# A change to a kernel

A Trainium2 kernel in Tile. Each change is traced through the code before it is run; then its result is given, and at the end why.

## The inputs

From the reference program:

~~~python
D_MODEL = 1024
BATCH = 1
SEQ = 512
DEPTH = 1
POOL_WINDOWS = (2, 4, 8, 16)
POOL_GROUPS = 4
POOL_W = D_MODEL // 2
POOL_GC = POOL_W // POOL_GROUPS
HEAD_DIM = 64
B_HEADS = 8
B_W = B_HEADS * HEAD_DIM
IDX_HEADS = 8
IDX_DIM = 32
DSA_TOPK = 256
C_HEADS = 8
C_KV_GROUPS = 2
C_W = C_HEADS * HEAD_DIM
KVW = C_KV_GROUPS * HEAD_DIM
CMP_LEN = 32
CMP_STRIDE = 16
SLC_LEN = 64
SLC_N = 16
WIN = 512
FORCE_BONUS = 1e4
N_BRANCH = 3
QBLK = 128
LN_EPS = 1e-5
NEG = -1e30
ALPHA = (2 * DEPTH) ** 0.25
BETA = (8 * DEPTH) ** -0.25
IN_WIDTHS = (POOL_W, POOL_W,
             B_W, HEAD_DIM, HEAD_DIM, B_W,
             IDX_HEADS * IDX_DIM, IDX_DIM, IDX_HEADS,
             C_W, KVW, KVW, KVW, KVW, KVW, KVW,
             C_HEADS * 3, C_W,
             N_BRANCH * D_MODEL)
N_IN = sum(IN_WIDTHS)
kernel_name = "hybrid_pool_dsa_nsa_deepnorm"
_drawn_inputs = setup_inputs
def setup_inputs(seed: int = 0) -> dict:
    key = jax.random.key(seed)
    ks = jax.random.split(key, 19)
    nrm = lambda k, shape, s: jax.random.normal(k, shape, jnp.float32) * s
    L, D = DEPTH, D_MODEL
    return {
        "x": nrm(ks[0], (BATCH, SEQ, D), 1.0),
        "w_in": nrm(ks[1], (L, D, N_IN), D ** -0.5),
        "b_in": nrm(ks[2], (L, N_IN), 0.02),
        "pool_w": nrm(ks[3], (L, POOL_GROUPS, POOL_GC, POOL_GC), POOL_GC ** -0.5),
        "pool_b": nrm(ks[4], (L, POOL_GROUPS, POOL_GC), 0.02),
        "pool_scale": 1.0 + nrm(ks[5], (L, POOL_W), 0.02),
        "cmp_pos_k": nrm(ks[6], (L, CMP_LEN, HEAD_DIM), 0.1),
        "cmp_pos_v": nrm(ks[7], (L, CMP_LEN, HEAD_DIM), 0.1),
        "cmp_w1_k": nrm(ks[8], (L, CMP_LEN * HEAD_DIM, HEAD_DIM), (CMP_LEN * HEAD_DIM) ** -0.5),
        "cmp_w2_k": nrm(ks[9], (L, HEAD_DIM, HEAD_DIM), HEAD_DIM ** -0.5),
        "cmp_w1_v": nrm(ks[10], (L, CMP_LEN * HEAD_DIM, HEAD_DIM), (CMP_LEN * HEAD_DIM) ** -0.5),
        "cmp_w2_v": nrm(ks[11], (L, HEAD_DIM, HEAD_DIM), HEAD_DIM ** -0.5),
        "w_proj_a": nrm(ks[12], (L, POOL_W, D), POOL_W ** -0.5 * BETA),
        "w_proj_b": nrm(ks[13], (L, B_W, D), B_W ** -0.5 * BETA),
        "w_proj_c": nrm(ks[14], (L, C_W, D), C_W ** -0.5 * BETA),
        "w_o": nrm(ks[15], (L, D, D), D ** -0.5 * BETA),
        "ln_g": 1.0 + nrm(ks[16], (L, D), 0.02),
        "ln_b": nrm(ks[17], (L, D), 0.02),
    }
def setup_inputs(seed=0):
    import zlib
    import numpy as np
    out = dict(_drawn_inputs(seed))
    spreads = {}
    factors = {'b_in': 8.0,
     'pool_b': 8.0,
     'pool_scale': 8.0,
     'cmp_pos_k': 8.0,
     'cmp_pos_v': 8.0,
     'cmp_w1_k': 8.0,
     'cmp_w2_k': 8.0,
     'cmp_w1_v': 4.354,
     'cmp_w2_v': 4.023,
     'w_proj_b': 3.043,
     'w_proj_c': 2.923,
     'ln_g': 2.86,
     'ln_b': 2.874}
    for name, (base, spread) in spreads.items():
        noise = np.random.default_rng([zlib.crc32(name.encode()), seed]).standard_normal(out[name].shape)
        drawn = base * np.exp(spread * noise) if base else spread * noise
        out[name] = __import__('jax').numpy.asarray(drawn.astype(out[name].dtype))
    for name, factor in factors.items():
        out[name] = (out[name] * factor).astype(out[name].dtype)
    return out
~~~

## The kernel

This version passes the check below. Parts that the changes do not touch are left out, as marked.

~~~python
from contextlib import ExitStack
import concourse.bass as bass
import concourse.tile as tile
from concourse import mybir
from concourse._compat import with_exitstack
F32 = mybir.dt.float32
F32R = mybir.dt.float32r
BF = mybir.dt.bfloat16
F16 = mybir.dt.float16
AF = mybir.ActivationFunctionType
OP = mybir.AluOpType
AX = mybir.AxisListType
PSUM = bass.MemoryType.PSUM
S = 512
D = 1024
NT = S // 128
KT = D // 128
NEG = -1e30
MARK = -3e38
PSC = 2.0 ** 14
ALPHA = 2.0 ** 0.25
NV = 352
I_IQ, I_KK, I_CQ, I_KC, I_VC, I_CZ, I_BQ, I_BZ, I_AX, I_AZ, I_G = (
    1, 3, 5, 9, 10, 11, 15, 19, 23, 27, 31)
NTILES = I_G + 24
EARLY = (0, I_KK)
@with_exitstack
def trunk(ctx, tc, a, out, dbg=None):
    nc = tc.nc
    dbg = dbg or (lambda *_: None)
    cp = ctx.enter_context(tc.tile_pool(name="cp", bufs=1))
    bp = ctx.enter_context(tc.tile_pool(name="bp", bufs=1))
    sp = ctx.enter_context(tc.tile_pool(name="sp", bufs=2))
    pd = ctx.enter_context(tc.tile_pool(name="pd", bufs=2, space=PSUM))
    pm = ctx.enter_context(tc.tile_pool(name="pm", bufs=1, space=PSUM))
    pq = ctx.enter_context(tc.tile_pool(name="pq", bufs=3, space=PSUM))
    pv = ctx.enter_context(tc.tile_pool(name="pv", bufs=2, space=PSUM))
    BUFS = {"x": 8, "wst": 2, "wh": 2, "wl": 2, "s": 3, "p": 2, "pt": 2, "q": 4, "k": 5, "z": 2, "y": 8, "b": 6}
    def big(tag, name, dt=F32, shape=(128, 2, 512)):
        return bp.tile(list(shape), dt, tag=tag, name=name, bufs=BUFS[tag])
# ... lines 41 to 44 left out
    def qps(name):
        return pq.tile([128, 512], F32, tag="pq", name=name)
    def mps(name):
        return pm.tile([128, 512], F32, tag="pm", name=name)
    def f(ap):
        return ap.bitcast(F32)
    def split(h, l, src):
        nc.scalar.activation(h, src, AF.Copy)
        nc.vector.tensor_sub(l, src, f(h))
    def mm3(ps, wh, wl, rh, rl, start, stop):
        nc.tensor.matmul(ps, wh, rh, start=start, stop=False)
        nc.tensor.matmul(ps, wh, rl, start=False, stop=False)
        nc.tensor.matmul(ps, wl, rh, start=False, stop=stop)
    def const(name):
        t = cp.tile(list(a[name].shape), F32, name=name)
        nc.sync.dma_start(t, a[name])
        return t
    POOL = [False]
    def load_w(src, n, tag="w"):
        st = big("wst", f"{tag}_st", F32, (128, 1024))
        h = big("wh", f"{tag}_h", F32R, (128, 1024))
        l = big("wl", f"{tag}_l", F32R, (128, 1024))
        with tc.high_priority():
            nc.sync.dma_start(st[:, :n], src)
            nc.scalar.activation(h[:, :n], st[:, :n], AF.Copy)
            eng = nc.gpsimd if POOL[0] else nc.vector
            eng.tensor_sub(l[:, :n], st[:, :n], f(h[:, :n]))
# ... lines 72 to 75 left out
    def load_x(k):
        st = big("b", "xst", F32, (128, 512))
        nc.sync.dma_start(st, a["xT"][:, k, :])
        split(xh[k // 2][:, k % 2, :], xl[k // 2][:, k % 2, :], st)
    def load_early(i, c, n):
        if c == 0:
            early[i] = [big(t, f"w{i}{t}", d, (128, 1024)) for t, d in (("wst", F32), ("wh", F32R), ("wl", F32R))]
        s = slice(c * 1024 // n, (c + 1) * 1024 // n)
        st, h, l = early[i]
        nc.sync.dma_start(st[:, s], a["wt"][i][:, s])
        split(h[:, s], l[:, s], st[:, s])
    with tc.high_priority():
        for k in range(KT):
            load_x(k)
            if k < 4:
                load_early(EARLY[k // 2], k % 2, 2)
    def X(part, k, s0=0, s1=S):
        return (xh, xl)[part][k // 2][:, k % 2, s0:s1]
    bias = const("bias")
    bhalf = cp.tile([128, NTILES], F32, name="bhalf")
    nc.vector.tensor_scalar(bhalf, bias, 0.5, None, op0=OP.mult)
    def dense(i, m=128, s0=0):
        wh, wl = early[i][1:] if i in early else load_w(a["wt"][i], 1024, f"w{i}")
        ps = dps(f"d{i}")
        n = S - s0
# ... lines 101 to 106 stand in the diff
    def lo(dst, src, b, h):
        nc.vector.scalar_tensor_tensor(dst, src, b, f(h), op0=OP.add, op1=OP.subtract)
    LOW, UPP = slice(0, 64), slice(64, 128)
    def keystack(name, ps, b, r):
        o = LOW if r == UPP else UPP
        kk = big("k", name, F32R)
        hi(kk[r, 0], ps[r], b[r])
        hi(kk[o, 0], ps[r], b[r])
        lo(kk[r, 1], ps[r], b[r], kk[r, 0])
# ... lines 116 to 125 stand in the diff
            lo(q[o, hh], ps[r], b[r], q[r, hh])
        return q
    VH = cp.tile([128, NT, 320], F16, name="vh")
    VL = cp.tile([128, NT, 320], F16, name="vl")
    IW = cp.tile([128, NT, 8], F32, name="iw")
    GS = cp.tile([128, NT, 24], F32, name="gs")
    vscale = cp.tile([128, 1], F32, name="vscale")
    yscale = cp.tile([128, 1], F32, name="yscale")
    ident = cp.tile([128, 128], F32, name="ident")
    def values():
        nc.sync.dma_start(ident, a["ident"])
        bve = big("b", "bve", F32, (128, NV))
        nc.sync.dma_start(bve, bass.AP(tensor=a["bve"].tensor, offset=a["bve"].offset, ap=[[0, 128], [1, NV]]))
        wv = []
        for c in range(4):
            st = big("wst", f"wvst{c}", F32, (128, 2, NV))
            h = big("y", f"wvh{c}", F32R, (128, 2, NV))
            l = big("y", f"wvl{c}", F32R, (128, 2, NV))
            with tc.high_priority():
                nc.sync.dma_start(st, a["wve"][:, 2 * c:2 * c + 2, :])
                split(h, l, st)
# ... lines 147 to 160 stand in the diff
        e2 = sm("ve2", 1, 1)
        nc.vector.tensor_reduce(e2, vm, AX.X, OP.max)
        nc.vector.tensor_scalar(e2, e2, 2.0 ** -100, None, op0=OP.max)
        eb = sp.tile([128, 1], mybir.dt.uint32, name="eb", bufs=1)
        nc.vector.tensor_scalar(eb, e2.bitcast(mybir.dt.uint32), 0x7F800000, None, op0=OP.bitwise_and)
        nc.vector.reciprocal(vscale, eb.bitcast(F32))
        nc.vector.tensor_scalar(vscale, vscale, 2.0 ** 13, None, op0=OP.mult)
        nc.vector.tensor_scalar(yscale, eb.bitcast(F32), 2.0 ** -14 / PSC, None, op0=OP.mult)
        for i in range(2):
            t, v = slice(2 * i, 2 * i + 2), vv[i]
            nc.scalar.activation(VH[:, t], v[:, :, :320], AF.Copy, scale=vscale)
            nc.vector.scalar_tensor_tensor(VL[:, t], v[:, :, :320], vscale, VH[:, t], op0=OP.mult, op1=OP.subtract)
            nc.vector.tensor_scalar(IW[:, t], v[:, :, 320:328], 8 ** -0.5 * 32 ** -0.5, None, op0=OP.mult)
            nc.scalar.activation(GS[:, t], v[:, :, 328:352], AF.Tanh, scale=0.5)
        nc.vector.tensor_scalar(GS, GS, 1.0, PSC * 0.5, op0=OP.add, op1=OP.mult)
# ... lines 176 to 189 stand in the diff
            q = q2[:, hh % 2, :384]
            r = [slice(32 * (hh ^ z), 32 * (hh ^ z) + 32) for z in range(4)]
            l, o = (r[2], r[3]) if hh % 2 == 0 else (r[3], r[2])
            nc.gpsimd.memset(f(q[o]), 0.0)
            hi(q[r[0]], ps[r[0]], b[r[0]])
            if hh % 2:
                hi(q[r[1]], ps[r[0]], b[r[0]])
            else:
                nc.vector.tensor_scalar(q[r[1]], ps[r[0]], b[r[0]], None, op0=OP.add)
            lo(q[l], ps[r[0]], b[r[0]], q[r[0]])
            QI.append(q)
    def index_scores(j):
        n = (j + 1) * 128
        acc = cp.tile([128, n], F32, name=f"acc{j}")
        for h in range(8):
            ps = qps(f"is{j}{h}")[:, :n]
            nc.tensor.matmul(ps, QI[h][:, (j - 1) * 128:j * 128], KI[:, :n], start=True, stop=True)
            rel = big("b", "rel", F32, (128, 512))[:, :n]
            nc.scalar.activation(rel, ps, AF.Relu)
            if h == 0:
# ... lines 210 to 215 stand in the diff
        negm[j] = acc
    def topk_round(j):
        m8 = sm("m8", 8, 6)
        nc.vector.max(m8, negm[j])
        nc.vector.match_replace(negm[j], m8, negm[j], MARK)
    def topk_end(j):
        nc.vector.tensor_scalar(negm[j], negm[j], MARK, NEG, op0=OP.not_equal, op1=OP.mult)
        dbg(f"negm{j}", negm[j])
# ... lines 224 to 240 stand in the diff
            for hf in range(2):
                nc.vector.scalar_tensor_tensor(
                    bk[64 * hf:64 * hf + 64, g],
                    ps[r, 16 * hf:16 * hf + 496].rearrange("p (n l) -> p n l", l=16), b[r],
                    pos[r, None, 16 * hf:16 * hf + 16].to_broadcast([64, 31, 16]),
                    op0=OP.add, op1=OP.add)
# ... lines 247 to 255 stand in the diff
        nc.vector.memset(z, 0.0)
        for g in range(2):
            c = slice(31 * g, 31 * g + 31)
            nc.vector.scalar_tensor_tensor(z[:, g, :, :31], th[:, None, c].to_broadcast([64, 4, 31]), 1.0,
                                           ps[:, None, c].to_broadcast([64, 4, 31]), op0=OP.add, op1=OP.mult)
# ... lines 261 to 283 stand in the diff
            if p < 2:
                nc.vector.tensor_sub(v32, v32, v1)
# ... lines 286 to 303 stand in the diff
                h = u * nh + i
                ps = qps("qk" + nm)[:, :n]
# ... lines 306 to 312 stand in the diff
                nc.scalar.activation(s[:, i], s[:, i], AF.Exp, scale=0.125, bias=nb[:, i:i + 1],
                                     accum_out=den[:, i:i + 1])
            r = sm("r", 4)
            nc.vector.reciprocal(r[:, :nh], den[:, :nh])
            if gate is None:
                nc.vector.tensor_scalar(r[:, :nh], r[:, :nh], PSC, None, op0=OP.mult)
            else:
                nc.vector.tensor_mul(r[:, :nh], r[:, :nh], gate[:, u * nh:(u + 1) * nh])
# ... lines 321 to 344 stand in the diff
                nc.tensor.matmul(ps[:, j, h, :], q, KCL[:, g, :], start=False, stop=True)
        s = big("b", "cs", F32, (128, 4, 4, 32))
        for j in range(NT):
            nc.vector.tensor_add(s[:, j], ps[:, j], mcmp[:, j, None, :].to_broadcast([128, 4, 32]))
        sv = s.rearrange("p j h n -> p (j h) n")
        mx, den, r = sm("cmx", 16, 1), sm("cden", 16, 1), sm("cr", 16, 1)
        nc.vector.tensor_reduce(mx, sv, AX.X, OP.max)
        nc.vector.tensor_sub(sv, sv, mx[:, :, None].to_broadcast([128, 16, 32]))
        nc.scalar.activation(sv, sv, AF.Exp, scale=0.125)
        nc.vector.tensor_reduce(den, sv, AX.X, OP.add)
        nc.vector.reciprocal(r, den)
        rv = r.rearrange("p (j h) -> p j h", h=4)
        nc.vector.tensor_mul(rv, rv, GS[:, :, 12 * g:12 * g + 12:3])
        nc.vector.tensor_scalar(rv[:, 0], rv[:, 0], rowv, None, op0=OP.mult)
        nc.vector.tensor_mul(sv, sv, r[:, :, None].to_broadcast([128, 16, 32]))
        p = big("b", "cpp", F16, (128, 2, 512))
        s2 = s.rearrange("p j h n -> p (j h n)")
        nc.scalar.activation(p[:, 0], s2, AF.Copy)
        nc.vector.tensor_sub(p[:, 1], s2, p[:, 0])
        pt = sp.tile([128, 8, 128], F16, name="cpt", bufs=1)
        nc.sync.dma_start_transpose(pt, p.rearrange("p z n -> p (z n)"))
        return pt
    def cmp_av(acc, j, g, pt):
        for e in range(2):
            for z, vp in ((0, 0), (0, 1), (0, 2), (1, 0), (1, 1)):
                nc.tensor.matmul(acc[:, e, :], VC[vp][:, g, 2 * e:2 * e + 2, :].rearrange("p a d -> p (a d)"),
                                 pt[:, 4 * z + j, :], start=False, stop=False, skip_group_check=True)
    def finish(acc, j, Z, y):
        c = slice(j * 128, j * 128 + 128)
        nc.vector.scalar_tensor_tensor(y[:, :, c], acc, yscale, Z[:, :, c], op0=OP.mult, op1=OP.mult)
    def psum_acc(name):
        return pv.tile([128, 2, 128], F32, tag="pv", name=name)
    YA = []
    PL = {}
    def pool_setup():
        plw = big("b", "plw", F32, (128, 4, 128))
        nc.sync.dma_start(plw, a["pool_w"])
        pl = big("k", "plhl", F32R, (128, 2, 4, 128))
        split(pl[:, 0], pl[:, 1], plw)
        PL["w"] = pl
        for n in ("pool_b", "pool_scale", "rcnt"):
# ... lines 386 to 392 stand in the diff
        for i in range(g + 1):
            nxt = big("b", "xs", F32, (128, 512))
            sft = 1 << i
            nc.gpsimd.tensor_add(nxt[:, sft:], cur[:, sft:], cur[:, :S - sft])
            nc.gpsimd.tensor_copy(nxt[:, :sft], cur[:, :sft])
            cur = nxt
        e = sm("pe", 16, 1)
        nc.vector.tensor_mul(e[:, :w - 1], cur[:, :w - 1], PL["rcnt"][:, :w - 1])
        nc.vector.tensor_sub(e[:, :w - 1], e[:, :w - 1], x0[:, :w - 1])
        nc.vector.scalar_tensor_tensor(x0, cur, 1.0 / w, x0, op0=OP.mult, op1=OP.subtract)
        nc.vector.tensor_copy(x0[:, :w - 1], e[:, :w - 1])
# ... lines 404 to 410 stand in the diff
        ph, pl = big("b", "ph", F32R, (128, 512)), big("b", "pl", F32R, (128, 512))
# ... lines 412 to 417 stand in the diff
            YA.append((big(t, f"yah{g}", F32R), big(t, f"yal{g}", F32R)))
        split(YA[g // 2][0][:, g % 2], YA[g // 2][1][:, g % 2], z)
        dbg(f"ya{g}", z)
# ... lines 421 to 427 stand in the diff
    def branch_d(d, br, Y, t, dst):
        wh, wl = load_w(a["wp"][br, d], 512, f"wp{br}")
        ps = dps("pp")
        for e in range(4):
# ... lines 432 to 530 stand in the diff
        YS[br] = []
        for g in range(2):
            h, l = big(t, f"yh{br}{g}", F32R), big(t, f"yl{br}{g}", F32R)
            split(h, l, src[g])
            YS[br].append((h, l))
# ... lines 536 to 545 stand in the diff
    lng, lnb = big("y", "lng", F32, (128, 1024)), big("y", "lnb", F32, (128, 1024))
    for t_, nme in ((lng, "ln_g"), (lnb, "ln_b")):
        nc.sync.dma_start(t_, bass.AP(tensor=a[nme].tensor, offset=a[nme].offset, ap=[[0, 128], [1, D]]))
    Zt = [big(t, f"z{i}", F32, (128, 1024)) for i, t in enumerate("szzy")]
    for t in range(NT):
        nc.sync.dma_start(Zt[t], a["x"][t * 128:(t + 1) * 128, :])
        nc.gpsimd.tensor_scalar(Zt[t], Zt[t], ALPHA, 1.0, op0=OP.mult, op1=OP.mult)
# ... lines 553 to 560 stand in the diff
            WO.append((h, l))
        for t in range(NT):
            ps = dps("wo")
            c = slice(t * 128, (t + 1) * 128)
            for k in range(KT):
                wh, wl = WO[k // 2]
                mm3(ps, MH[k // 4][:, k % 4, c], ML[k // 2][:, k % 2, c], wh[:, k % 2], wl[:, k % 2],
                    k == 0, k == KT - 1)
            z = Zt[t][:, hf * 512:(hf + 1) * 512]
            nc.vector.scalar_tensor_tensor(z, ps, 0.5, z, op0=OP.mult, op1=OP.add)
            if hf == 0:
                continue
            z = Zt[t]
            st = sm("bst", 12)
            for q in range(2):
                nc.vector.bn_stats(st[:, 6 * q:6 * q + 6], z[:, 512 * q:512 * q + 512])
            mv, ve, y, e = sm("mv", 2), sm("ve", 1), sm("rs", 1), sm("nw", 1)
            nc.vector.bn_aggr(mv, st)
            nc.vector.tensor_scalar(ve, mv[:, 1:2], 1e-5, None, op0=OP.add)
            nc.scalar.activation(y, ve, AF.Sqrt)
            nc.vector.reciprocal(y, y)
            nc.vector.tensor_mul(e, y, y)
            nc.vector.tensor_mul(e, e, ve)
            nc.vector.tensor_scalar(e, e, -0.5, 1.5, op0=OP.mult, op1=OP.add)
            nc.vector.tensor_mul(y, y, e)
            for q in range(2):
                c = slice(512 * q, 512 * q + 512)
                nc.vector.scalar_tensor_tensor(z[:, c], z[:, c], mv[:, 0:1], lng[:, c], op0=OP.subtract, op1=OP.mult)
            for q in range(2):
                c = slice(512 * q, 512 * q + 512)
                nc.vector.scalar_tensor_tensor(z[:, c], z[:, c], y, lnb[:, c], op0=OP.mult, op1=OP.add)
                nc.sync.dma_start(out[t * 128:(t + 1) * 128, c], z[:, c])
def layout(v):
    import numpy as np
    v = {k: np.asarray(x) for k, x in v.items()}
# ... lines 596 to 603 left out
    tiles = [np.concatenate([col["b_k"], col["i_k"], col["i_k"]])]
    tiles += np.split(col["i_q"], 2)
    for g in range(2):
        tiles.append(np.concatenate([col[n][64 * g:64 * g + 64] for n in ("c_ks", "c_kw")]))
    for n in ("c_q", "c_kc", "c_vc", "c_z", "b_q", "b_z", "a_x", "a_z"):
        tiles += np.split(col[n], len(col[n]) // 128)
    for d in range(8):
        tiles += [col["g"][1024 * br + 128 * d:1024 * br + 128 * d + 128] for br in range(3)]
    ix = np.stack(tiles)
    vi = np.concatenate([col[n] for n in ("b_v", "c_vs", "c_vw", "i_w", "c_g")])
    c = np.ascontiguousarray
    r = {
        "x": x,
        "xT": c(x.T.reshape(8, 128, S).transpose(1, 0, 2)),
        "wt": c(w.reshape(8, 128, -1)[:, :, ix].transpose(2, 1, 0, 3).reshape(NTILES, 128, 1024)),
        "bias": c(b[ix].T),
        "wve": c(w[:, vi].reshape(8, 128, NV).transpose(1, 0, 2)),
        "bve": c(b[vi]),
# ... lines 622 to 637 left out
    r["cmask"] = np.concatenate([np.zeros((128, 384), f4), np.where(t[None] <= t[:, None], 0, NEG).astype(f4)], 1)
# ... lines 639 to 645 left out
    return {k: c(x) for k, x in r.items()}
def kernel(**inputs):
    import concourse.bacc as _bacc
    from concourse.bass_utils import run_bass_kernel_spmd as _run
    nc = _bacc.Bacc("TRN2", target_bir_lowering=False, num_devices=1)
    arrays, args = {}, {}
    for name, v in layout(inputs).items():
        arrays[f"in_{name}_dram"] = v
        args[name] = nc.dram_tensor(f"in_{name}_dram", v.shape, mybir.dt.from_np(v.dtype), kind="ExternalInput").ap()
    out = nc.dram_tensor("out_0_dram", (S, D), F32, kind="ExternalOutput").ap()
    with tile.TileContext(nc, schedule_with_timeline_sim=True) as tc:
        trunk(tc, args, out)
    r = _run(nc, [arrays], core_ids=[0])
    return r.results[0]["out_0_dram"].reshape(1, S, D)
~~~

## The check

Each version is built for the chip and then run in the instruction-level simulator with its race detector on. The run must end, and the outputs must be finite and agree with the reference within bounds. A version can fail by a data race, a semaphore race, a deadlock, NaN or inf, wrong values, a read of memory that it has not written, or a refusal by the build. The simulator fills memory that was never written with NaN and refuses most reads of bytes that still belong to an earlier tile. Tile gives a tile its slot at its first write; tiles of one tag take their slots in the order in which the code first writes them, while other ready work may be reordered; a deadlock over slots is found when the kernel is built. The race detector takes semaphore waits and drains, with what follows from them, as order. Queue order serves between TensorE's matmuls and transposes, except in the row-tile case below; on another engine it does not order a compute instruction's write after an earlier compute instruction's read, whatever the distance. It also counts as data races, when nothing orders them, two engines on one PSUM bank and 32-partition quadrant, reads included; two matmuls from different row tiles of one tiling mode into one bank and quadrant; and two Pool instructions in which different Q7 cores both read or both write the same 16 partitions, the cores being counted from each operand's start partition. A wait on an engine's compute instruction covers its earlier compute instructions. Most reads of SBUF or PSUM bytes last written under another tensor's name are refused, padding included.

## Change 1, to the kernel above

~~~diff
--- before.py
+++ after.py
@@ -101,6 +101,7 @@
         for k in range(KT):
             w = slice(k * 128, k * 128 + m)
             mm3(ps[:m, :n], wh[:, w], wl[:, w], X(0, k, s0), X(1, k, s0), k == 0, k == KT - 1)
+            yield
         return ps[:, :n], bias[:, i:i + 1]
     def hi(dst, src, b):
         nc.scalar.activation(dst, src, AF.Identity, bias=b)
@@ -116,10 +117,10 @@
         nc.scalar.activation(kk[o, 1], f(kk[r, 1]), AF.Copy)
         return kk
     def keypair(g):
-        ps, b = dense(I_KK + g)
+        ps, b = yield from dense(I_KK + g)
         return [keystack(f"kk{g}{i}", ps, b, (LOW, UPP)[i]) for i in range(2)]
     def queries(i, name):
-        ps, b = dense(i)
+        ps, b = yield from dense(i)
         q = big("q", name, F32R)
         for hh, r, o in ((0, LOW, UPP), (1, UPP, LOW)):
             hi(q[r, hh], ps[r], b[r])
@@ -147,14 +148,19 @@
             wv.append((h, l))
         vv = [big("s", f"v32{i}", F32, (128, 2, NV)) for i in range(2)]
         mx = sm("vmx", NT, 1)
-        for t in range(NT):
-            ps = qps(f"ve{t}")[:, :NV]
+        for ts in ((0, 1, 2), (3,)):
+            ps = {t: qps(f"ve{t}")[:, :NV] for t in ts}
             for k in range(KT):
-                mm3(ps, X(0, k, t * 128, t * 128 + 128), X(1, k, t * 128, t * 128 + 128),
-                    wv[k // 2][0][:, k % 2, :], wv[k // 2][1][:, k % 2, :], k == 0, k == KT - 1)
-            v = vv[t // 2][:, t % 2]
-            nc.vector.tensor_add(v, ps, bve)
-            nc.vector.tensor_reduce(mx[:, t:t + 1], v[:, :320], AX.X, OP.max, apply_absolute_value=True)
+                for t in ts:
+                    mm3(ps[t], X(0, k, t * 128, t * 128 + 128), X(1, k, t * 128, t * 128 + 128),
+                        wv[k // 2][0][:, k % 2, :], wv[k // 2][1][:, k % 2, :], k == 0, k == KT - 1)
+                    yield
+            for t in ts:
+                v = vv[t // 2][:, t % 2]
+                nc.vector.tensor_add(v, ps[t], bve)
+                nc.vector.tensor_reduce(mx[:, t:t + 1], v[:, :320], AX.X, OP.max, apply_absolute_value=True)
+        yield
+        yield
         nc.vector.tensor_reduce(mx[:, :1], mx, AX.X, OP.max)
         vm = mps("vmt")[:, :128]
         nc.tensor.transpose(vm, mx[:, :1].to_broadcast([128, 128]), ident)
@@ -176,14 +182,14 @@
     KI = cp.tile([128, 512], F32R, name="ki")
     QI, KB, negm = [], [], {}
     def dsa_keys():
-        ps, b = dense(0, m=96)
+        ps, b = yield from dense(0, m=96)
         hi(KI[64:96], ps[64:96], b[64:96])
         hi(KI[0:32], ps[64:96], b[64:96])
         lo(KI[32:64], ps[64:96], b[64:96], KI[64:96])
         lo(KI[96:128], ps[64:96], b[64:96], KI[64:96])
         KB.append(keystack("kb", ps, b, LOW))
     def index_queries(i):
-        ps, b = dense(I_IQ + i, s0=128)
+        ps, b = yield from dense(I_IQ + i, s0=128)
         for hh in range(4):
             if hh % 2 == 0:
                 q2 = big("y", f"qi{i}{hh}", F32R)
@@ -210,6 +216,7 @@
                 nc.vector.tensor_scalar(acc, rel, IW[:, j, 0:1], None, op0=OP.mult)
             else:
                 nc.vector.scalar_tensor_tensor(acc, rel, IW[:, j, h:h + 1], acc, op0=OP.mult, op1=OP.add)
+            yield
         dg = acc[:, j * 128:n]
         nc.vector.tensor_add(dg, dg, cmask[:, 384:512])
         dbg(f"score{j}", acc)
@@ -224,17 +231,15 @@
     KCH = cp.tile([128, 2, 32], F32R, name="kch")
     KCL = cp.tile([128, 2, 32], F32R, name="kcl")
     VC = [cp.tile([128, 2, 4, 64], BF, name=f"vc{p}") for p in range(3)]
-    def compress(i, nm, m):
+    CP = {}
+    def compress_in(i, nm):
         pos = const("pos" + nm)
         w1s = big("y", "w1s", F32, (128, 16, 64))
         w1h = big("y", "w1h", F32R, (128, 16, 64))
         w1l = big("y", "w1l", F32R, (128, 16, 64))
         nc.sync.dma_start(w1s, a["w1" + nm])
         split(w1h, w1l, w1s)
-        w2s, w2h, w2l = (big("b", n, d, (64, m)) for n, d in (("w2s", F32), ("w2h", F32R), ("w2l", F32R)))
-        nc.sync.dma_start(w2s, a["w2" + nm])
-        split(w2h, w2l, w2s)
-        ps, b = dense(i)
+        ps, b = yield from dense(i)
         bk = big("y", "bk", F32, (128, 2, 31, 16))
         for g in range(2):
             r = (LOW, UPP)[g]
@@ -247,9 +252,17 @@
         bh = big("y", "bkh", F32R, (128, 62, 16))
         bl = big("y", "bkl", F32R, (128, 62, 16))
         split(bh, bl, bk.rearrange("p g n l -> p (g n) l"))
+        CP[nm] = w1h, w1l, bh, bl
+    def compress_mid(nm, m):
+        w2s, w2h, w2l = (big("b", n, d, (64, m)) for n, d in (("w2s", F32), ("w2h", F32R), ("w2l", F32R)))
+        nc.sync.dma_start(w2s, a["w2" + nm])
+        split(w2h, w2l, w2s)
+        w1h, w1l, bh, bl = CP[nm]
         ps = mps("cp" + nm)[:64, :62]
         for l in range(16):
             mm3(ps, w1h[:, l, :], w1l[:, l, :], bh[:, :, l], bl[:, :, l], l == 0, l == 15)
+            if l % 4 == 3:
+                yield
         th = sp.tile([64, 62], F32, name="th", bufs=1)
         nc.scalar.activation(th, ps, AF.Tanh, scale=0.5)
         z = big("b", "hz", F32, (64, 2, 4, 32))
@@ -261,23 +274,23 @@
         zh = big("b", "hth", F32R, (64, 2, 4, 32))
         zl = big("b", "htl", F32R, (64, 2, 4, 32))
         split(zh, zl, z)
-        return zh, zl, w2h, w2l
+        CP[nm] = zh, zl, w2h, w2l
     def compress_k():
-        HH, HL, w2h, w2l = compress(I_KC, "k", 128)
+        HH, HL, w2h, w2l = CP["k"]
         ps = mps("kc")[:, :64].rearrange("p (g n) -> p g n", g=2)
         mm3(ps, w2h, w2l, HH[:, :, 0, :], HL[:, :, 0, :], True, True)
         nc.scalar.activation(KCH, ps, AF.Copy, scale=0.5)
         nc.vector.scalar_tensor_tensor(KCL, ps, 0.5, f(KCH), op0=OP.mult, op1=OP.subtract)
+        yield
     def compress_v():
-        HH, HL, w2h, w2l = compress(I_VC, "v", 64)
+        HH, HL, w2h, w2l = CP["v"]
         bmask = const("bmask")
         v32 = sp.tile([128, 2, 64], F32, name="vc32", bufs=1)
+        ps = mps("vc")[:, :128].rearrange("p (g d) -> p g d", g=2)
         for g in range(2):
-            ps = mps("vc")[:, :64]
-            mm3(ps, HH[:, g].rearrange("p r n -> p (r n)"), HL[:, g].rearrange("p r n -> p (r n)"),
+            mm3(ps[:, g], HH[:, g].rearrange("p r n -> p (r n)"), HL[:, g].rearrange("p r n -> p (r n)"),
                 w2h, w2l, True, True)
-            nc.vector.tensor_scalar(v32[:, g], ps, vscale, 0.5, op0=OP.mult, op1=OP.mult)
-        dbg("vc32", v32)
+        nc.vector.tensor_scalar(v32, ps, vscale, 0.5, op0=OP.mult, op1=OP.mult)
         for p in range(3):
             v1 = sp.tile([128, 2, 64], BF, name="vc1", bufs=2)
             nc.vector.tensor_copy(v1, v32)
@@ -286,18 +299,23 @@
             for g in range(2):
                 nc.vector.tensor_mul(VC[p][:, g], v1[:, g, None, :].to_broadcast([128, 4, 64]),
                                      bmask[:, :, None].to_broadcast([128, 4, 64]))
+        yield
     def silu2(i, dst):
-        ps, b = dense(i)
+        ps, b = yield from dense(i)
         nc.scalar.activation(dst, ps, AF.Tanh, scale=0.5, bias=bhalf[:, i:i + 1])
         nc.gpsimd.tensor_scalar(dst, dst, 1.0, 1.0, op0=OP.add, op1=OP.mult)
         nc.vector.scalar_tensor_tensor(dst, ps, b, dst, op0=OP.add, op1=OP.mult)
-    def unit(nm, acc, j, Q, K, mask, vcol, gate, start, between):
-        n = (j + 1) * 128
-        nk = j + 1
-        nsub = 1 if j < 2 else 2
-        nh = 4 // nsub
-        pt = big("pt", "pt" + nm, F16, (128, 2 * nsub * nh * nk, 128))
-        for u in range(nsub):
+    class Unit:
+        def __init__(self, nm, acc, j, Q, K, mask, vcol, gate, start):
+            self.nm, self.acc, self.j, self.Q, self.K = nm, acc, j, Q, K
+            self.mask, self.vcol, self.gate, self.start = mask, vcol, gate, start
+            self.nsub = 1 if j < 2 else 2
+            self.pt = None
+        def front(self, u):
+            nm, j, Q, K, gate = self.nm, self.j, self.Q, self.K, self.gate
+            n, nk = (j + 1) * 128, j + 1
+            nsub = self.nsub
+            nh = 4 // nsub
             s = big("s", "s" + nm, F32, (128, nh, n))
             mx, den = sm("mx", 4), sm("den", 4)
             for i in range(nh):
@@ -306,7 +324,8 @@
                 q = Q[h // 2][:, h % 2, j * 128:(j + 1) * 128]
                 nc.tensor.matmul(ps, q, K[:, 0, :n], start=True, stop=False)
                 nc.tensor.matmul(ps, q, K[:, 1, :n], start=False, stop=True)
-                nc.vector.tensor_tensor_reduce(s[:, i], ps, mask, 1.0, -3e38, OP.add, OP.max, mx[:, i:i + 1])
+                nc.vector.tensor_tensor_reduce(s[:, i], ps, self.mask, 1.0, -3e38, OP.add, OP.max, mx[:, i:i + 1])
+                yield
             nb = sm("nb", 4)
             nc.vector.tensor_scalar(nb[:, :nh], mx[:, :nh], -0.125, None, op0=OP.mult)
             for i in range(nh):
@@ -321,24 +340,29 @@
             p = big("p", "p" + nm, F16, (128, 2, nh, n))
             for i in range(nh):
                 nc.scalar.activation(p[:, 0, i], s[:, i], AF.Copy, scale=r[:, i:i + 1])
-                last = nc.vector.scalar_tensor_tensor(p[:, 1, i], s[:, i], r[:, i:i + 1], p[:, 0, i],
-                                                      op0=OP.mult, op1=OP.subtract)
+                self.last = nc.vector.scalar_tensor_tensor(p[:, 1, i], s[:, i], r[:, i:i + 1], p[:, 0, i],
+                                                           op0=OP.mult, op1=OP.subtract)
             m = 2 * nh * nk
-            nc.sync.dma_start_transpose(pt[:, u * m:(u + 1) * m, :], p.rearrange("p z i n -> p (z i n)"))
-            between(last)
-        if nsub == 1:
-            pw = pt.rearrange("p (z s i k) t -> p z i k s t", z=2, s=2, i=2)
-        else:
-            pw = pt.rearrange("p (s z i k) t -> p z i k s t", s=2, z=2, i=2)
-        for k in range(nk):
-            for z, v in ((0, VH), (0, VL), (1, VH)):
-                for hf in range(2):
-                    nc.tensor.matmul(acc[64 * hf:64 * hf + 64], v[:, k, vcol:vcol + 64], pw[:, z, hf, k],
-                                     start=start, stop=False, skip_group_check=True)
-                start = False
+            if u == 0:
+                self.pt = big("pt", "pt" + nm, F16, (128, nsub * m, 128))
+            nc.sync.dma_start_transpose(self.pt[:, u * m:(u + 1) * m, :], p.rearrange("p z i n -> p (z i n)"))
+        def back(self):
+            if self.nsub == 1:
+                pw = self.pt.rearrange("p (z s i k) t -> p z i k s t", z=2, s=2, i=2)
+            else:
+                pw = self.pt.rearrange("p (s z i k) t -> p z i k s t", s=2, z=2, i=2)
+            start = self.start
+            for k in range(self.j + 1):
+                for z, v in ((0, VH), (0, VL), (1, VH)):
+                    for hf in range(2):
+                        nc.tensor.matmul(self.acc[64 * hf:64 * hf + 64], v[:, k, self.vcol:self.vcol + 64],
+                                         pw[:, z, hf, k], start=start, stop=False, skip_group_check=True)
+                    start = False
+                yield
     def cmp_probs(g, Q):
         ps = mps("sc").rearrange("p (j h n) -> p j h n", j=4, h=4)
         for j in range(NT):
+            yield
             for h in range(4):
                 q = Q[h // 2][:, h % 2, j * 128:(j + 1) * 128]
                 nc.tensor.matmul(ps[:, j, h, :], q, KCH[:, g, :], start=True, stop=False)
@@ -386,7 +410,7 @@
             PL[n] = const(n)
     def pool_x(g):
         w = 2 << g
-        ps, b = dense(I_AX + g)
+        ps, b = yield from dense(I_AX + g)
         x0 = big("b", "x0", F32, (128, 512))
         nc.scalar.activation(x0, ps, AF.Identity, bias=b)
         cur = x0
@@ -404,7 +428,7 @@
         PL["x", g] = x0
     def pool_z(g):
         z = PL["z", g] = big("b", "za", F32, (128, 512))
-        silu2(I_AZ + g, z)
+        yield from silu2(I_AZ + g, z)
         nc.gpsimd.tensor_scalar(z, z, PL["pool_scale"][:, g:g + 1], 0.5, op0=OP.mult, op1=OP.mult)
     def pool_y(g):
         z = PL["z", g]
@@ -412,6 +436,7 @@
         split(ph, pl, PL["x", g])
         ps = mps("pool")
         mm3(ps, PL["w"][:, 0, g], PL["w"][:, 1, g], ph, pl, True, True)
+        yield
         nc.vector.scalar_tensor_tensor(z, ps, PL["pool_b"][:, g:g + 1], z, op0=OP.add, op1=OP.mult)
         if g % 2 == 0:
             t = ("k", "q")[g // 2]
@@ -421,7 +446,7 @@
     M32 = []
     def gate_d(d, br):
         i = I_G + 3 * d + br
-        ps, b = dense(i)
+        ps, b = yield from dense(i)
         t = big("b", "tg", F32, (128, 512))
         nc.scalar.activation(t, ps, AF.Tanh, scale=0.5, bias=bhalf[:, i:i + 1])
         return t
@@ -432,99 +457,153 @@
             w = slice(e * 128, e * 128 + 128)
             yh, yl = Y[e // 2]
             mm3(ps, wh[:, w], wl[:, w], yh[:, e % 2], yl[:, e % 2], e == 0, e == 3)
+            yield
         nc.vector.scalar_tensor_tensor(dst, t, 1.0, ps, op0=OP.add, op1=OP.mult)
     tga = {}
     def merge_g(d):
-        tga[d] = gate_d(d, 0)
+        tga[d] = yield from gate_d(d, 0)
     def merge_a(d):
         if d + 1 < KT:
-            merge_g(d + 1)
+            yield from merge_g(d + 1)
         t = tga[d]
         if d % 2 == 0:
             M32.append(big("y", f"m{d}"))
-        branch_d(d, 0, YA, t, M32[d // 2][:, d % 2])
+        yield from branch_d(d, 0, YA, t, M32[d // 2][:, d % 2])
     kk, qc, qb, zc, zb, cpt = {}, {}, {}, {}, {}, {}
     YC, YB = [], []
     def gate(d, g, i, e, name):
         if e == 0:
             d[g] = big("z", name)
-        silu2(i, d[g][:, e])
+        yield from silu2(i, d[g][:, e])
     def f_kk(g):
-        kk[g] = keypair(g)
+        kk[g] = yield from keypair(g)
     def f_qc(g, e):
-        qc.setdefault(g, []).append(queries(I_CQ + 2 * g + e, f"cq{g}{e}"))
+        q = yield from queries(I_CQ + 2 * g + e, f"cq{g}{e}")
+        qc.setdefault(g, []).append(q)
     def f_qb(g, e):
-        qb.setdefault(g, []).append(queries(I_BQ + 2 * g + e, f"bq{g}{e}"))
+        q = yield from queries(I_BQ + 2 * g + e, f"bq{g}{e}")
+        qb.setdefault(g, []).append(q)
     def f_zc(g, e):
-        gate(zc, g, I_CZ + 2 * g + e, e, f"zc{g}")
+        yield from gate(zc, g, I_CZ + 2 * g + e, e, f"zc{g}")
     def f_zb(g, e):
-        gate(zb, g, I_BZ + 2 * g + e, e, f"zb{g}")
+        yield from gate(zb, g, I_BZ + 2 * g + e, e, f"zb{g}")
     def f_cp(g):
-        cpt[g] = cmp_probs(g, qc[g])
-    class Fill:
-        def __init__(self, items, every, late=0.0):
-            self.items, self.every, self.n = list(items), every, -late
-        def __call__(self, last=None):
-            self.n += self.every
-            while self.items and self.n >= 1:
-                self.n -= 1
-                fn, *args = self.items.pop(0)
-                fn(*args)
+        cpt[g] = yield from cmp_probs(g, qc[g])
+    def f_pool():
+        pool_setup()
+        return
+        yield
+    class Stream:
+        def __init__(self, items):
+            self.items, self.cur, self.credit, self.done = list(items), None, 0.0, set()
+        def step(self, n=1.0):
+            self.credit += n
+            while self.credit >= 1:
+                if self.cur is None:
+                    if not self.items:
+                        return False
+                    self.key = self.items.pop(0)
+                    self.cur = self.key[0](*self.key[1:])
+                try:
+                    next(self.cur)
+                    self.credit -= 1
+                except StopIteration:
+                    self.cur = None
+                    self.done.add((self.key[0].__name__, *(z for z in self.key[1:] if isinstance(z, int))))
+            return True
+        def until(self, *keys):
+            while any(k not in self.done for k in keys):
+                assert self.step(1.0), keys
         def rest(self):
-            for fn, *args in self.items:
-                fn(*args)
+            while self.step(1.0):
+                pass
     cmask = const("cmask")
-    dsa_keys()
-    f_kk(0)
-    values()
-    f_qc(0, 0)
-    f_qc(0, 1)
+    ctx.enter_context(tc.manual_schedule(engines={mybir.EngineType.PE}))
+    st = Stream([(dsa_keys,)])
+    st2 = Stream([(f_kk, 0)])
+    for _ in range(KT + 1):
+        st.step()
+        st2.step()
+    Stream([(index_queries, 0), (f_qc, 0, 0), (values,), (index_queries, 1), (f_qc, 0, 1)]).rest()
     mcmp, rowv = const("mcmp"), const("rowv")
-    def nsa(g, fill, js):
-        YC.append(big("y", f"yc{g}"))
-        def end(j, acc):
-            cmp_av(acc, j, g, cpt[g])
-            finish(acc, j, zc[g], YC[g])
-        before = None
-        for j in js:
-            acc = psum_acc(f"yc{g}{j}")
+    POOL[0] = True
+    F = Stream([(compress_in, I_KC, "k"), (compress_in, I_VC, "v"), (f_zc, 0, 0), (compress_mid, "k", 128),
+                (f_zc, 0, 1), (compress_k,), (compress_mid, "v", 64), (f_qc, 1, 0), (compress_v,), (f_cp, 0),
+                (f_qc, 1, 1), (f_kk, 1), (f_zc, 1, 0), (f_zc, 1, 1), (f_pool,),
+                (pool_x, 0), (pool_z, 0), (pool_x, 1), (pool_y, 0), (pool_z, 1), (f_cp, 1),
+                (f_qb, 0, 0), (pool_y, 1), (f_qb, 0, 1), (f_zb, 0, 0), (f_zb, 0, 1),
+                (pool_x, 2), (pool_z, 2), (pool_x, 3), (pool_y, 2), (pool_z, 3), (merge_g, 0), (pool_y, 3)] +
+               [(f_qb, 1, 0), (f_qb, 1, 1), (f_zb, 1, 0), (f_zb, 1, 1)] +
+               [(merge_a, d) for d in range(KT)])
+    ix = Stream([(index_scores, j) for j in (1, 2, 3)])
+    while ix.step():
+        F.step(0.8)
+    rounds = [(topk_round, j) for _ in range(16) for j in (1, 2, 3)] + [(topk_end, j) for j in (1, 2, 3)]
+    tkn = [0.0]
+    def tk(n):
+        tkn[0] += n
+        while rounds and tkn[0] >= 1:
+            tkn[0] -= 1
+            fn, j = rounds.pop(0)
+            fn(j)
+    work = []
+    for g in range(2):
+        for j in (3, 2, 1, 0):
+            for br in range(2):
+                work.append(("c", g, j, br))
+    for g in range(2):
+        for j in range(NT):
+            work.append(("b", g, j, 0))
+    LAG = 2
+    backs = []
+    accs = {}
+    nsub = 0
+    def tick(n):
+        F.step(n)
+    def flush(limit):
+        while backs and backs[0][0] <= limit:
+            _, un, w = backs.pop(0)
+            kind, g, j, br = w
+            for _ in un.back():
+                tick(RATE[kind] * 0.1)
+            if kind == "b":
+                F.until(("f_zb", g, 0), ("f_zb", g, 1))
+                finish(un.acc, j, zb[g], YB[g])
+            elif br == 1:
+                F.until(("f_cp", g), ("compress_v",), ("f_zc", g, 0), ("f_zc", g, 1))
+                cmp_av(un.acc, j, g, cpt[g])
+                finish(un.acc, j, zc[g], YC[g])
+    RATE = {"c": 8.0, "b": 9.0}
+    for w in work:
+        kind, g, j, br = w
+        if kind == "c":
+            if br == 0:
+                accs[w[:3]] = psum_acc(f"yc{g}{j}")
+            F.until(*([("f_kk", g)] if g else []), *([("f_qc", g, e) for e in range(2)] if g else []))
+            if j == 3 and br == 0:
+                YC.append(big("y", f"yc{g}"))
             gv = GS[:, j, :].rearrange("p (h b) -> p h b", b=3)
-            for br in range(2):
-                unit(f"c{g}{j}{br}", acc, j, qc[g], kk[g][br], cmask[:, (3 - j) * 128:], 64 + 128 * br + 64 * g,
-                     gv[:, 4 * g:4 * g + 4, 1 + br], br == 0, fill)
-            if before:
-                end(*before)
-            before = (j, acc)
-        end(*before)
-    POOL[0] = True
-    tk = Fill([(topk_round, j) for _ in range(16) for j in (1, 2, 3)] + [(topk_end, j) for j in (1, 2, 3)], 2.7, 2.7 * 5)
-    def paced(fill, tk):
-        def go(last):
-            fill()
-            with tc.issue_after(last.ins):
-                tk()
-        return go
-    fill = Fill([(compress_k,), (index_queries, 0), (compress_v,), (index_queries, 1), (f_cp, 0), (index_scores, 1),
-                 (index_scores, 2), (f_zc, 0, 0), (index_scores, 3), (f_zc, 0, 1),
-                 (f_qc, 1, 0), (f_qc, 1, 1), (f_kk, 1), (f_zc, 1, 0), (f_zc, 1, 1), (pool_setup,),
-                 (pool_x, 0), (pool_z, 0), (pool_x, 1), (pool_y, 0), (pool_z, 1)], 1.9)
-    nsa(0, paced(fill, tk), (3, 2, 1, 0))
-    fill.rest()
-    fill = Fill([(f_cp, 1), (f_qb, 0, 0), (f_qb, 0, 1), (f_zb, 0, 0), (f_zb, 0, 1),
-                 (pool_x, 2), (pool_y, 1), (pool_z, 2), (pool_x, 3), (pool_y, 2), (pool_z, 3), (merge_g, 0),
-                 (pool_y, 3)], 1.1)
-    nsa(1, paced(fill, tk), (3, 2, 1, 0))
-    fill.rest()
-    tk.rest()
-    fill = Fill([(f_qb, 1, 0), (f_qb, 1, 1), (f_zb, 1, 0), (f_zb, 1, 1)] +
-                [(merge_a, d) for d in range(KT)], 1.0)
-    for g in range(2):
-        YB.append(big("y", f"yb{g}"))
-        for j in range(NT):
-            acc = psum_acc(f"yb{g}{j}")
-            unit(f"b{g}{j}", acc, j, qb[g], KB[0], cmask[:, 384:] if j == 0 else negm[j], 0, None, True, fill)
-            finish(acc, j, zb[g], YB[g])
-    fill.rest()
+            un = Unit(f"c{g}{j}{br}", accs[w[:3]], j, qc[g], kk[g][br], cmask[:, (3 - j) * 128:],
+                      64 + 128 * br + 64 * g, gv[:, 4 * g:4 * g + 4, 1 + br], br == 0)
+        else:
+            F.until(("f_qb", g, 0), ("f_qb", g, 1))
+            if j == 0:
+                YB.append(big("y", f"yb{g}"))
+            if j:
+                tk(100)
+            un = Unit(f"b{g}{j}", psum_acc(f"yb{g}{j}"), j, qb[g], KB[0], cmask[:, 384:] if j == 0 else negm[j],
+                      0, None, True)
+        for u in range(un.nsub):
+            for _ in un.front(u):
+                tick(RATE[kind] * 0.6 / (4 // un.nsub))
+            with tc.issue_after(un.last.ins):
+                tk(2.3)
+            nsub += 1
+            tick(RATE[kind] * 0.15)
+            flush(nsub - LAG)
+        backs.append((nsub, un, w))
+    flush(1000)
+    F.rest()
     POOL[0] = False
     YS = {}
     for br, (src, t) in ((1, (YB, "q")), (2, (YC, "k"))):
@@ -536,10 +615,14 @@
     MH = [big("pt", f"mh{i}", F32R, (128, 4, 512)) for i in range(2)]
     ML = [big(t, f"ml{i}", F32R) for i, t in enumerate("sspp")]
     for d in range(KT):
-        tg = {br: gate_d(d, br) for br in (2, 1)}
+        tg = {}
+        def gates_d():
+            for br in (2, 1):
+                tg[br] = yield from gate_d(d, br)
+        Stream([(gates_d,)]).rest()
         m = M32[d // 2][:, d % 2]
         for br in (2, 1):
-            branch_d(d, br, YS[br], tg[br], tg[br])
+            Stream([(branch_d, d, br, YS[br], tg[br], tg[br])]).rest()
             nc.gpsimd.tensor_add(m, m, tg[br])
         split(MH[d // 4][:, d % 4], ML[d // 2][:, d % 2], m)
         dbg(f"m{d}", m)
@@ -553,8 +636,7 @@
     for hf in range(2):
         WO = []
         for c in range(4):
-            tag = "x" if hf == 0 or c < 0 else "x"
-            h, l = big(tag, f"woh{hf}{c}", F32R), big(tag, f"wol{hf}{c}", F32R)
+            h, l = big("x", f"woh{hf}{c}", F32R), big("x", f"wol{hf}{c}", F32R)
             st = big("wst", "wo_st", F32)
             nc.sync.dma_start(st, a["wo"][hf, c])
             split(h, l, st)
~~~

### Trace

1. Hunks in order.
 - `dense` becomes a generator that yields after each k; it uses pd PSUM and the wst/wh/wl tags.
 - `keypair`, `queries`, `dsa_keys`, `index_queries`, `silu2`, `pool_x`, `gate_d` and the `f_*` helpers other than `f_pool` delegate with `yield from`.
 - `values` runs its four token tiles as groups (0,1,2) and (3), holding three pq banks; the eight `wv` tiles stay in tag y.
 - `index_scores` yields per head.
 - `compress` splits into `compress_in` (tag y) and `compress_mid` (tag b, the pm bank); state passes through `CP`.
 - `compress_v` puts both groups in one pm bank.
 - `unit` becomes `Unit.front`/`back`; pt is made at u == 0.
 - `Fill` becomes `Stream`; PE gets `manual_schedule`; the top-level order is new: `dsa_keys` with `f_kk`, then `(index_queries, 0), (f_qc, 0, 0), (values,), (index_queries, 1), (f_qc, 0, 1)`, then compression interleaved with scores, then units with a lag of 2.
 - The tail wraps gates and branches in Streams; the `tag` expression for WO becomes plain "x".

2. Opening pair. `for _ in range(KT + 1)` steps each stream nine times: eight yields, then the ninth resumes after k = 7, emits the evacuation and ends. Two pd banks are open together, and the pool for dense has bufs=2. Weights come from `early[0]` and `early[I_KK]`, one wst/wh/wl slot each out of two. No third slot is needed here. Closed.

3. Three accumulators in `values`. Do groups interleave inside one bank? Each `ps[t]` is its own `qps` tile of [128, 512] fp32, a 2 KiB bank; three are live and pq has 3. The start flag falls at k == 0 in each separate bank, so no group clears another's bits; the Trainium skill's PSUM page gives a zero region of one bank by the written quadrants. Tile 3 takes a fourth pq slot, which becomes free only when `tensor_add(v, ps[0], bve)` has run, after k = 7 of tile 0. The two bare yields emit nothing. Closed for the banks; the SBUF side is next.

4. Tag y during `values`. BUFS gives `"y": 8`. In c = 0..3 the loop writes `h = big("y", f"wvh{c}", ...)` and `l = big("y", f"wvl{c}", ...)`: eight tiles. Readers: in group (0,1,2), k = 0,1 read `wv[0]`, k = 2,3 `wv[1]`, k = 4,5 `wv[2]`, k = 6,7 `wv[3]`. Group (3) reads all four again. The last reader of `wvh0`/`wvl0` is therefore tile 3 at k = 1, so all eight must be resident before any is given back.

5. What else occupies tag y then? Before the change `values()` ran right after `f_kk(0)`, and `index_queries` came later from a Fill, so y was empty. Now `(index_queries, 0)` is drained first. Its body has `if hh % 2 == 0: q2 = big("y", f"qi{i}{hh}", F32R)`, which makes two tiles, qi00 and qi02, written by `memset`, `hi` and `lo`, and kept in `QI`. Their readers are `nc.tensor.matmul(ps, QI[h][...], KI...)` in `index_scores` for j = 1, 2, 3, traced by `ix` after this whole Stream has finished. Neither can be released during `values`.

6. Slot count by hand. Tiles of a tag are first written in code order:
 - qi00 in slot 0, qi02 in slot 1.
 - wvh0, wvl0 in 2 and 3; wvh1, wvl1 in 4 and 5; wvh2, wvl2 in 6 and 7.
 - wvh3 has no slot.
 `f_qc` uses tag q, and `v32` uses tag s, so neither changes this. The sum is 2 + 8 = 10 against 8.

7. Can something free a slot for wvh3? The candidates:
 - wvh0: needs tile 3's matmuls at k = 0,1. These stand behind group one's k = 6,7 on PE, which read wvh3 and wvl3. Under `manual_schedule(engines={...PE})` PE keeps code order. Even with free ordering, tile 3 needs a pq bank, and all three belong to ve0..ve2, which are read out only after their k = 7.
 - wvh1, wvh2: the same tile 3 reads.
 - qi00, qi02: need the `index_scores` matmuls, which come later on PE and also need pq banks.
 The cycle is wvh3 split → slot → tile 3 matmul → tile 0 k = 6 → wvh3 split.

8. Does `tc.high_priority()` around the wv splits let them take slots before the qi tiles? That would put qi00 after the wv tiles and the cycle would vanish, since `index_queries` could hold its pd bank while `values` drains. But first writes within a tag follow code order, and qi00's `memset` is emitted before the first wv write because `Stream.rest` exhausts `index_queries(0)` first. Priority therefore gives no escape.

9. `compress_in` against QI. With four QI tiles held, w1s, w1h and w1l make seven and bk eight; bkh reuses w1s, and bkl must wait for a ninth. Here the waiting writes are on other engines, `index_scores` does not read them, and `while ix.step(): F.step(0.8)` gives F about 19 steps, mostly two 8-step dense runs and part of a third. `compress_mid`, which needs bkl on PE, comes after `f_zc`, past the end of the scores. Waiting only, no cycle.

10. `compress_v`: the two groups sit in disjoint column ranges of one pm bank. Each group's `start=True` clears bits for the bank, but the first group is complete by then and its data stay, as the PSUM page of the Trainium skill says only bits are cleared. `vscale` is written in `values` earlier. `KI` and `KB` are written by `dsa_keys`, ahead of their readers. `Unit.pt` is created at u == 0, before its transpose writes it, and read in `back` later. No fault found there.

11. Weighing. Steps 4 to 8 give a slot cycle that rests on printed counts and depends on no timing; the later places show waiting or legal reuse. The build should meet it while allocating `values`, before any simulated run. Residual doubt lies only in how first writes are ordered within tag y. The forecast is a deadlock over y slots.

Verdict before the run: it deadlocks (chance of passing: 5 in 100).

### Result

The version deadlocked.

~~~text
DeadlockException: Deadlock detected!
Tile wvh3_331 (needed by I-334, InstActivation from kernel.py::52) is waiting for a slot of tag 'y' of pool 'bp' (bufs=8); all of that tag's slots are held by qi00_255, qi02_264, wvh0_313, wvh1_319, wvh2_325, wvl0_314, wvl1_320, wvl2_326.
Tile w10_st_675 (needed by I-678, InstDMACopy from kernel.py::68) is waiting for a slot of tag 'wst' of pool 'bp' (bufs=2); all of that tag's slots are held by w9_st_575, wvst3_330.
Tile w9_h_576 (needed by I-579, InstActivation from kernel.py::69) is waiting for a slot of tag 'wh' of pool 'bp' (bufs=2); all of that tag's slots are held by w2_h_468, w6_h_517.
If the tiles on a line above must be live at the same time, raise bufs= for their tag or give some of them another tag.
  line 738, in kernel: with tile.TileContext(nc, schedule_with_timeline_sim=True) as tc:
~~~

## Trying a fix

Steps 4 to 7 found it: qi00 and qi02 hold two of y's eight slots, so wvh3 gets none; the w9/w10 lines follow. `values` goes first. Equally, PE-ordered `pool_y(2)` awaits b slots, and `f_zb(1,0)` awaits `qb0`'s q slots; both move.

~~~diff
--- before.py
+++ after.py
@@ -525,5 +525,5 @@
         st.step()
         st2.step()
-    Stream([(index_queries, 0), (f_qc, 0, 0), (values,), (index_queries, 1), (f_qc, 0, 1)]).rest()
+    Stream([(values,), (index_queries, 0), (f_qc, 0, 0), (index_queries, 1), (f_qc, 0, 1)]).rest()
     mcmp, rowv = const("mcmp"), const("rowv")
     POOL[0] = True
@@ -533,6 +533,5 @@
                 (pool_x, 0), (pool_z, 0), (pool_x, 1), (pool_y, 0), (pool_z, 1), (f_cp, 1),
                 (f_qb, 0, 0), (pool_y, 1), (f_qb, 0, 1), (f_zb, 0, 0), (f_zb, 0, 1),
-                (pool_x, 2), (pool_z, 2), (pool_x, 3), (pool_y, 2), (pool_z, 3), (merge_g, 0), (pool_y, 3)] +
-               [(f_qb, 1, 0), (f_qb, 1, 1), (f_zb, 1, 0), (f_zb, 1, 1)] +
+                (pool_x, 2), (pool_z, 2), (pool_y, 2), (pool_x, 3), (pool_z, 3), (merge_g, 0), (pool_y, 3)] +
                [(merge_a, d) for d in range(KT)])
     ix = Stream([(index_scores, j) for j in (1, 2, 3)])
@@ -587,4 +586,6 @@
                       64 + 128 * br + 64 * g, gv[:, 4 * g:4 * g + 4, 1 + br], br == 0)
         else:
+            if g and j == 0:
+                F.items[:0] = [(f_qb, 1, 0), (f_qb, 1, 1), (f_zb, 1, 0), (f_zb, 1, 1)]
             F.until(("f_qb", g, 0), ("f_qb", g, 1))
             if j == 0:
~~~

With `values` first, its eight y tiles are released by tile 3 before qi00 needs a slot. Putting `pool_y(2)` before `pool_x(3)` keeps tag b at six while `yal0` waits for a k slot. The second pair of `qb` tiles now comes after the last reads of the first. The remaining risk is another slot cycle under the fixed PE order, or a race that the deadlock hid. Chance of passing: 70 in 100.

The patched version passed the check.

The run confirms that the patched order builds and passes the check; it was not run on a chip. Putting `values` first cures the slot cycle. It gives up having `index_queries(0)` and `f_qc(0, 0)` ahead of `values`. No run tested the moves of `pool_y(2)` and the second `qb` pair alone, so their need is unproven. "released by tile 3 before qi00 needs a slot" is too strong: qi00's first write may wait for that release.

## Why change 1 failed

By the stated Tile rule a tile takes its slot at its first write, and tiles of one tag are first written in code order. A tile whose last reader stands behind the waiting one on PE, whose order is now manual, cannot give its slot up. Before the change `values()` was called before any tile of `QI` existed, so tag y was free for all eight weight tiles.

On a chip. The build stops while the instructions are being ordered, so no program exists and nothing reaches a chip.

The trace in hindsight. Steps 4 to 8 decided it. Step 3 is false in "Tile 3 takes a fourth pq slot": pq has `bufs=3`, so tile 3 is the fourth tile and reuses one of three slots, as step 7 itself assumes.

The failing build settles the doubt left in step 11, as step 8 had argued: `tc.high_priority()` did not put the wv tiles first. Step 9's case is still there in the patched version, where the `QI` tiles still precede `compress_in`; its passing run bears out waiting without a cycle. No second fault showed in any run. The b and q slot cycles that the try feared were not reached by the failing build and not isolated by the passing one.

To carry over. When a reordering lets one phase's long-lived tiles precede another phase that fills the same tag, add the live tiles at the peak against `bufs`. Also check whether a later accumulator rereads the earlier tiles while every PSUM bank it could take is held.
